# A change to a kernel

A Trainium2 kernel in Tile. Each change is traced through the code before it is run; then its result is given, and at the end why.

## The inputs

From the reference program:

~~~python
D_MODEL = 1024
BATCH = 1
SEQ = 512
DEPTH = 2
MEM_LEN = 256
EPS = 1e-6
NEG_INF = -1e30
FORCE_SCORE = 1e4
CONV_CH = 512
CONV_WIDTH = 31
NSA_HEADS = 8
NSA_KV_GROUPS = 2
NSA_HEAD_DIM = 64
CMP_BLOCK = 32
CMP_STRIDE = 16
CMP_HIDDEN = 256
SLC_BLOCK = 64
N_SELECT = 16
WINDOW = 512
NSA_QBLOCK = 64
MLA_HEADS = 4
Q_RANK = 384
KV_RANK = 256
QK_NOPE = 128
QK_ROPE = 64
V_DIM = 128
ROPE_THETA = 10000.0
ATTN_QBLOCK = 128
REL_BUCKETS = 32
REL_MAX_DIST = 128
XATTN_HEADS = 4
XATTN_HEAD_DIM = 128
FFN_HIDDEN = -(-8 * D_MODEL // (3 * 256)) * 256
IN_SIZES = (2 * CONV_CH, NSA_HEADS * NSA_HEAD_DIM, 6 * NSA_KV_GROUPS * NSA_HEAD_DIM, 3 * NSA_HEADS, Q_RANK, KV_RANK, QK_ROPE, 3 * D_MODEL)
IN_COLS = 2 * CONV_CH + NSA_HEADS * NSA_HEAD_DIM + 6 * NSA_KV_GROUPS * NSA_HEAD_DIM + 3 * NSA_HEADS + Q_RANK + KV_RANK + QK_ROPE + 3 * D_MODEL
kernel_name = 'hybrid_conformer_nsa_mla_block'
~~~

The reference program's inputs, by name, type and shape:

~~~text
x: float32 [1, 512, 1024]
mem: float32 [1, 256, 1024]
positions: int32 [1, 512]
rel_bias: float32 [32, 8]
norm_mix: float32 [2, 1024]
norm_xattn: float32 [2, 1024]
norm_mem: float32 [2, 1024]
norm_ffn: float32 [2, 1024]
norm_final: float32 [1024]
w_in: float32 [2, 1024, 6104]
conv_w: float32 [2, 31, 512]
conv_b: float32 [2, 512]
conv_ln_g: float32 [2, 512]
conv_ln_b: float32 [2, 512]
w_branch_conv: float32 [2, 512, 1024]
cmp_pos_k: float32 [2, 32, 64]
cmp_w1_k: float32 [2, 2048, 256]
cmp_b1_k: float32 [2, 256]
cmp_w2_k: float32 [2, 256, 64]
cmp_pos_v: float32 [2, 32, 64]
cmp_w1_v: float32 [2, 2048, 256]
cmp_b1_v: float32 [2, 256]
cmp_w2_v: float32 [2, 256, 64]
w_branch_nsa: float32 [2, 512, 1024]
mla_norm_q: float32 [2, 384]
mla_norm_kv: float32 [2, 256]
w_uq: float32 [2, 384, 768]
w_ukv: float32 [2, 256, 1024]
w_branch_mla: float32 [2, 512, 1024]
w_out: float32 [2, 1024, 1024]
w_xq: float32 [2, 1024, 512]
w_xkv: float32 [2, 1024, 1024]
w_xo: float32 [2, 512, 1024]
w_gate_up: float32 [2, 1024, 5632]
w_down: float32 [2, 2816, 1024]
~~~

## The kernel

This version passes the check below. Parts that the changes do not touch are left out, as marked.

~~~python
import math
from contextlib import ExitStack
import concourse.bass as bass
import concourse.tile as tile
from concourse import mybir
from concourse._compat import with_exitstack
F32 = mybir.dt.float32
F32R = mybir.dt.float32r
I32 = mybir.dt.int32
AF = mybir.ActivationFunctionType
OP = mybir.AluOpType
PSUM = bass.MemoryType.PSUM
DRAM = bass.MemoryType.DRAM
L = 2
T = 512
D = 1024
NT = T // 128
KD = D // 128
MEM = 256
EPS = 1e-6
NEG = -1e30
CH = 512
TAPS = 31
HEADS = 8
# ... lines 25 to 30 stand in the diff
Z_M = 3032
def pieces(value, bits, n):
    out = []
    for _ in range(n - 1):
        e = math.frexp(value)[1]
        step = 2.0 ** (e - bits)
        part = math.floor(value / step) * step
        out.append(part)
# ... lines 39 to 41 left out
def kernel_body(ctx, tc, x, mem, positions, rel_bias, norm_mix, norm_xattn, norm_mem, norm_ffn, norm_final,
                      w_in, conv_w, conv_b, conv_ln_g, conv_ln_b, w_branch_conv,
                      cmp_pos_k, cmp_w1_k, cmp_b1_k, cmp_w2_k, cmp_pos_v, cmp_w1_v, cmp_b1_v, cmp_w2_v, w_branch_nsa,
                      mla_norm_q, mla_norm_kv, w_uq, w_ukv, w_branch_mla, w_out,
                      w_xq, w_xkv, w_xo, w_gate_up, w_down,
                      c_ident, c_onehot, c_freq, out, dbg=None):
    nc = tc.nc
    cst = ctx.enter_context(tc.tile_pool(name="cst", bufs=1))
    sb = ctx.enter_context(tc.tile_pool(name="sb", bufs=1))
    ps = ctx.enter_context(tc.tile_pool(name="ps", bufs=1, space=PSUM))
    dr = ctx.enter_context(tc.tile_pool(name="dr", bufs=1, space=DRAM))
    BUFS = {"op": 36, "P": 6, "PTh": 2, "PTl": 2, "raw": 2, "wh": 3, "wl": 3, "o8": 1, "u": 2, "ca": 4, "BT": 1,
            "st": 16, "st2": 8, "gB": 1, "vec": 1, "kc": 1, "vc": 1, "g24": 1, "rst": 1, "vT": 1, "gm": 2}
    PBUFS = {"mm": 3, "pv": 1, "s": 2, "t": 2}
    def new(tag, shape=(128, 512), dt=F32, name=None):
        return sb.tile(list(shape), dt, name=name or tag, tag=tag, bufs=BUFS[tag])
    def bank(tag, name=None):
        return ps.tile([128, 512], F32, name=name or f"ps_{tag}", tag=tag, bufs=PBUFS[tag])
    def f(ap):
        return ap.bitcast(F32)
    def mm3(o, lh, ll, rh, rl, start, stop):
        nc.tensor.matmul(o, lh, rh, start=start, stop=False)
        nc.tensor.matmul(o, lh, rl, start=False, stop=False)
        nc.tensor.matmul(o, ll, rh, start=False, stop=stop)
    def hilo(hi, lo, src, scale=None):
        if scale is None:
            nc.scalar.copy(hi, src)
            nc.vector.tensor_tensor(lo, src, f(hi), op=OP.subtract)
        else:
            nc.scalar.activation(hi, src, AF.Copy, scale=scale)
            nc.vector.scalar_tensor_tensor(lo, src, scale, f(hi), op0=OP.mult, op1=OP.subtract)
    def load(parts):
        raw = new("raw", (128, 2048))
        for view, src in parts(raw):
            nc.sync.dma_start(view, src)
        return raw
    def unit(src, shape):
        n = math.prod(shape)
        h = new("wh", (128, 1024), F32R)
        l = new("wl", (128, 1024), F32R)
        names = " ".join("abc"[:len(shape)])
        kw = dict(zip("abc", shape))
        hv = h[:, :n].rearrange(f"p ({names}) -> p {names}", **kw) if len(shape) > 1 else h[:, :n]
        lv = l[:, :n].rearrange(f"p ({names}) -> p {names}", **kw) if len(shape) > 1 else l[:, :n]
        hilo(hv, lv, src)
        return hv, lv
    def unit2(src, shape):
# ... lines 89 to 91 left out
        hilo(v[0], v[1], src)
        return v
    def fm_blocks(w, cols, kt):
        per = 2048 // (kt * 128)
        for i in range(0, len(cols), per):
            c = cols[i:i + per]
            n = len(c)
            def parts(raw):
                rv = raw[:, :kt * n * 128].rearrange("p (k c) -> p k c", k=kt)
                j = 0
                while j < n:
                    e = j + 1
                    while e < n and c[e] == c[e - 1] + 128:
                        e += 1
                    yield (rv[:, :, j * 128:e * 128],
                           w[:, c[j]:c[j] + (e - j) * 128].rearrange("(k p) c -> p k c", p=128))
                    j = e
            raw = load(parts)
# ... lines 110 to 121 stand in the diff
    nc.vector.memset(ones, 1.0)
    mhalf = cst.tile([128, 8], F32, name="mhalf")
    nc.vector.memset(mhalf, -0.5)
    zero1 = cst.tile([128, 1], F32, name="zero1")
    nc.vector.memset(zero1, 0.0)
    for i in range(24):
        w = bank("s")
        nc.tensor.matmul(w[:, 0:128], ones, ones, start=True, stop=True)
    xd = dr.tile([T, D], F32, name="xd")
    vd = dr.tile([HEADS, NBIAS], F32, name="vd")
    hTh = cst.tile([128, KD, T], F32R, name="hTh")
    hTl = cst.tile([128, KD, T], F32R, name="hTl")
    def hx(k):
        return hTh[:, k, :], hTl[:, k, :]
    def rows_bcast(src, n):
        return bass.AP(tensor=src.tensor, offset=src.offset, ap=[[0, 128], [1, n]])
    def load_gain(vec):
        g = new("gB", (128, D))
# ... lines 140 to 160 left out
    def turn(src, n):
        tp = bank("t")
# ... lines 163 to 165 left out
    def norm_to_hT(halves, g, t):
        for i, h in enumerate(norm_rows(halves, g)):
            tp = turn(h, 4).rearrange("p (k c) -> p k c", k=4)
            hilo(hTh[:, 4 * i:4 * i + 4, t * 128:(t + 1) * 128], hTl[:, 4 * i:4 * i + 4, t * 128:(t + 1) * 128], tp)
    def show(name, ap, view=None):
        if dbg is not None and name in dbg:
            dst = dbg[name] if view is None else view(dbg[name])
            nc.sync.dma_start(dst, ap)
# ... lines 174 to 203 left out
    def bias_rows():
# ... lines 205 to 207 left out
        for c0, c1 in ((0, 512), (512, NBIAS)):
            oh = new("ca", name="oh")
# ... lines 210 to 215 left out
    def back(ap, first, step, n):
        return bass.AP(tensor=ap.tensor, offset=ap.offset + first, ap=[list(x) for x in ap.ap[:-1]] + [[-step, n]])
    seen = cst.tile([128, 1], F32, name="seen")
# ... lines 219 to 223 left out
    def tm_gemm(accs, units, ks, kt):
        held = []
        def run(group, t):
            for k, wh, wl in group:
                xh, xl = ks(k)
                xh, xl = xh[:, t * 128:(t + 1) * 128], xl[:, t * 128:(t + 1) * 128]
                o = accs[t][:, 0:wh.shape[-1]]
                nc.tensor.matmul(o, xh, wh, start=k == 0, stop=False)
                nc.tensor.matmul(o, xh, wl, start=False, stop=False)
                nc.tensor.matmul(o, xl, wh, start=False, stop=k == kt - 1)
# ... lines 234 to 255 left out
    def mix(l, x_src, g_mix, x_now, more_x):
        W = w_in[l]
        def tm_load(k0):
            def parts(raw):
                rv = raw[:, :4 * 344].rearrange("p (k c) -> p k c", k=4)
# ... lines 261 to 289 left out
        g24 = new("g24", (128, NT, 24))
        kraw = new("P", name="kraw")
        V = [[new("op", dt=F32R) for g in range(2)] for b in range(2)]
        Vv = [[V[b][g].rearrange("p (j c) -> p j c", j=4) for g in range(2)] for b in range(2)]
# ... lines 294 to 298 left out
        def rope(dst, src, n, t):
            s4 = src.rearrange("p h (q d) -> p h q d", q=2)
            d4 = dst.rearrange("p h (q d) -> p h q d", q=2)
            tmp = new("P", name="rt")
            nc.vector.tensor_tensor(tmp[:, 0:n * 64].rearrange("p (h d) -> p h d", d=32),
                                    src.rearrange("p h (q d) -> p (h q) d", q=2),
                                    cosT[:, t, None, :].to_broadcast([128, 2 * n, 32]), op=OP.mult)
            nc.vector.tensor_tensor(d4[:, :, 0, :], s4[:, :, 1, :],
                                    nsinT[:, t, None, :].to_broadcast([128, n, 32]), op=OP.mult)
            nc.vector.tensor_tensor(d4[:, :, 1, :], s4[:, :, 0, :],
                                    sinT[:, t, None, :].to_broadcast([128, n, 32]), op=OP.mult)
            nc.vector.tensor_tensor(dst, dst, tmp[:, 0:n * 64].rearrange("p (h d) -> p h d", h=n), op=OP.add)
        accs = tm_accs(("mm", "mm", "mm", "pv"))
        for t in tm_gemm(accs, x_units(), hx, KD):
            a = accs[t]
            nc.scalar.activation(g24[:, t, :], a[:, 256:280], AF.Tanh, scale=0.5)
            nc.vector.tensor_scalar(g24[:, t, :], g24[:, t, :], 1.0, 0.5, op0=OP.add, op1=OP.mult)
            for b in range(2):
                for g in range(2):
                    o = b * 128 + g * 64
# ... lines 319 to 328 stand in the diff
            nc.gpsimd.memset(u[:, 0:TAPS - 1], 0.0)
            th = new("ca", name="th")
            nc.scalar.activation(th, p, AF.Tanh, scale=0.5)
            nc.vector.scalar_tensor_tensor(u[:, TAPS - 1:], th, 1.0, pa, op0=OP.add, op1=OP.mult)
            c = new("ca", name="ca")
            us[m] = c
            tc.cur_priority += 100000
            nc.vector.tensor_scalar(c, u[:, 0:T], cw[:, m, 0:1], cb[:, m:m + 1], op0=OP.mult, op1=OP.add)
# ... lines 337 to 342 stand in the diff
        krot = new("P", name="krot")
        for t in range(NT):
            c = slice(t * 64, (t + 1) * 64)
            rope(krot[:, c].rearrange("p (h d) -> p h d", h=1), kraw[:, c].rearrange("p (h d) -> p h d", h=1), 1, t)
        kpe = (new("op", dt=F32R), new("op", dt=F32R))
        tp = bank("t")
        for t in range(NT):
            nc.tensor.transpose(tp[0:64, t * 128:(t + 1) * 128], krot[:, t * 64:(t + 1) * 64], ident)
        stack_k(kpe[0], kpe[1], tp, False)
        conv(1)
# ... lines 353 to 356 left out
        for i, wu in enumerate(fm_blocks(W, [Z_CQ, Z_CQ + 128, Z_CQ + 256, Z_CKV, Z_CKV + 128], KD)):
            p = bank("mm")
            fm_gemm(p, wu, hx, KD)
            q = new("P", name="sq")
# ... lines 361 to 365 left out
            lat.append((new("op", dt=F32R), new("op", dt=F32R)))
            hilo(lat[i][0], lat[i][1], p, gl[:, i:i + 1])
        cqT, ckvT = lat[:3], lat[3:]
        means = bank("mm")
        for i, q in enumerate(sq):
            for t in range(NT):
# ... lines 372 to 374 left out
        nc.vector.tensor_scalar(rst[:, 8:16], means[:, 0:8], EPS, None, op0=OP.add)
        nc.gpsimd.tensor_tensor(rst[:, 0:8], rst[:, 8:16], mhalf, op=OP.pow)
        X = []
        K2 = [[None, None], [None, None]]
        Q2 = [None] * HEADS
        cols = [Z_KC, Z_VC, Z_KS, Z_KW] + [Z_Q + 128 * i for i in range(4)]
        blocks = fm_blocks(W, cols, KD)
        def nsa_block(i):
            wu = next(blocks)
            p = bank("mm")
            fm_gemm(p, wu, hx, KD)
            if i < 2:
                xt = new(("o8", "BT")[i], (128, 16, 2, 64), F32R, name="xt")
                nc.gpsimd.memset(f(xt[:, :, :, 2 * NCMP:]), 0.0)
                for g in range(2):
                    xf = new("u", (128, T + TAPS - 1), name="xf")
                    xv = xf[:, 0:496].rearrange("p (k c) -> p k c", k=16)
                    r = slice(g * 64, g * 64 + 64)
                    for q in range(2):
                        o = slice(q * 64, q * 64 + 64)
                        base = p[r]
                        view = bass.AP(tensor=base.tensor, offset=base.offset + q,
                                       ap=[list(base.ap[0]), [2, 16], [16, NCMP]])
                        nc.vector.tensor_tensor(xv[o], view, pos2[i][o][:, :, None].to_broadcast([64, 16, NCMP]),
                                                op=OP.add)
                    hilo(xt[:, :, 0, g * NCMP:(g + 1) * NCMP], xt[:, :, 1, g * NCMP:(g + 1) * NCMP], xv)
                X.append(xt)
            elif i < 4:
                for g in range(2):
                    K2[i - 2][g] = (new("op", dt=F32R), new("op", dt=F32R))
                    stack_k(K2[i - 2][g][0], K2[i - 2][g][1], p, g == 1)
            else:
                for o in range(2):
                    h = 2 * (i - 4) + o
                    Q2[h] = new("op", dt=F32R)
                    stack_q(Q2[h], p, o == 1, 0.125)
        kc = new("kc", (128, 2, 2, 32), F32R)
        nc.vector.memset(f(kc), 0.0)
        vc = new("vc", (64, 2, 128), F32R)
        nc.vector.memset(f(vc), 0.0)
        def w2_parts(w, reps):
            def parts(raw):
                rv = raw[:, :reps * 128].rearrange("p (k r c) -> p k r c", k=2, r=reps)
                for r in range(reps):
                    yield rv[:, :, r, :], w.rearrange("(k p) c -> p k c", p=128)
            return parts
        nt = 2 * NCMP
        def compress_in(i, p):
            w1 = (cmp_w1_k[l], cmp_w1_v[l])[i]
            xt = X[i]
            for k0 in range(0, 16, 8):
                raw = load(lambda raw: [(raw.rearrange("p (k c) -> p k c", k=8),
                                         w1[k0 * 128:(k0 + 8) * 128, :].rearrange("(k p) c -> p k c", p=128))])
                rv = raw.rearrange("p (k c) -> p k c", k=8)
                for k1 in range(0, 8, 4):
                    wh, wl = unit(rv[:, k1:k1 + 4, :], (4, 256))
                    for k2 in range(4):
                        k = k0 + k1 + k2
                        nc.tensor.matmul(p[:, 0:256], xt[:, k, :, :], wh[:, k2, :], start=k == 0, stop=False)
                        nc.tensor.matmul(p[:, 0:256], xt[:, k, :, :], wl[:, k2, :], start=False, stop=k == 15)
                    yield
        def compress_out(i, p):
            b1 = new("P", name="b1")[0:64, 0:256]
            vec = (cmp_b1_k, cmp_b1_v)[i]
            nc.scalar.dma_start(b1, bass.AP(tensor=vec.tensor, offset=vec[l].offset, ap=[[0, 64], [1, 256]]))
            h1 = new("P", name="h1")[0:64, 0:256]
            u = new("P", name="gu")[0:64, 0:256]
            nc.vector.tensor_tensor(h1[0:nt], p[0:nt, 0:256], b1[0:nt], op=OP.add)
            nc.vector.tensor_tensor(h1[0:nt], h1[0:nt], p[64:64 + nt, 0:256], op=OP.add)
            nc.vector.tensor_tensor(u[0:nt], h1[0:nt], h1[0:nt], op=OP.mult)
            nc.vector.tensor_scalar(u[0:nt], u[0:nt], 0.044715, 1.0, op0=OP.mult, op1=OP.add)
            nc.vector.tensor_tensor(u[0:nt], u[0:nt], h1[0:nt], op=OP.mult)
            nc.scalar.activation(u[0:nt], u[0:nt], AF.Tanh, scale=math.sqrt(2.0 / math.pi))
            nc.vector.scalar_tensor_tensor(h1[0:nt], u[0:nt], 1.0, h1[0:nt], op0=OP.add, op1=OP.mult)
            tp = bank("t")
            for k in range(2):
                nc.tensor.transpose(tp[:, k * 64:k * 64 + nt], h1[0:nt, k * 128:(k + 1) * 128], ident[0:nt, 0:nt])
            hT = new("P", (128, 2, 2, 64), F32R, name="h1T")
            tv = tp[:, 0:128].rearrange("p (k c) -> p k c", k=2)[:, :, 0:nt]
            hilo(hT[:, 0, :, 0:nt], hT[:, 1, :, 0:nt], tv, 0.5)
# ... lines 455 to 499 left out
        for m in range(2):
            tp = bank("mm")
# ... lines 502 to 517 left out
        def scales():
# ... lines 519 to 526 left out
            raw = load(lambda raw: [(raw.rearrange("p (k c) -> p k c", k=2),
                                     w_ukv[l].rearrange("(k p) c -> p k c", p=128))])
            rv = raw.rearrange("p (k h c) -> p k h c", k=2, h=4)
# ... lines 530 to 554 left out
        o_mla = []
# ... lines 556 to 559 left out
        def probabilities(h):
            P = []
            for i in range(NT):
                n = (i + 1) * 128
                q = slice(i * 128, (i + 1) * 128)
                S = bank("s")
# ... lines 566 to 573 left out
                nc.vector.tensor_tensor_reduce(out=p[:, 0:n], in0=o, in1=mask[:, 512 - n:512],
                                               scale=rst[:, 8 + i:9 + i],
# ... lines 576 to 581 left out
        def mixed(h, P):
            pv = bank("pv")
            for j in range(NT):
                tp = bank("t")
# ... lines 586 to 588 left out
                ph, pl = new("PTh", dt=F32R), new("PTl", dt=F32R)
# ... lines 590 to 614 left out
        for _ in cin[0]:
# ... lines 616 to 618 left out
        for _ in cin[1]:
# ... lines 620 to 622 left out
        for _ in cin[0]:
# ... lines 624 to 626 left out
        for _ in cin[1]:
# ... lines 628 to 633 left out
        cT = []
        def conv_stats(ts):
            for t in ts:
                tp = bank("mm")
                for m in range(4):
                    nc.tensor.transpose(tp[:, m * 128:(m + 1) * 128], us[m][:, t * 128:(t + 1) * 128], ident)
                st = new("st2", (128, 8), name="bn")
                mv = new("st2", (128, 8), name="mv")
                nc.vector.bn_stats(st[:, 0:6], tp)
                nc.vector.bn_aggr(mv[:, 0:2], st[:, 0:6])
                nc.vector.tensor_scalar(mv[:, 2:3], mv[:, 1:2], EPS, None, op0=OP.add)
                nc.gpsimd.tensor_tensor(mv[:, 3:4], mv[:, 2:3], mhalf[:, 0:1], op=OP.pow)
                c = new("op", name="cn")
                nc.vector.tensor_scalar(c, tp, mv[:, 0:1], mv[:, 3:4], op0=OP.subtract, op1=OP.mult)
                cn.append(c)
        hb = new("st2", (128, 8), name="hb")
        nc.vector.tensor_scalar(hb[:, 0:4], lg, 0.5, None, op0=OP.mult)
        nc.vector.tensor_scalar(hb[:, 4:8], lb, 0.5, None, op0=OP.mult)
        def conv_swish(ms):
            for m in ms:
                tp = bank("mm")
                for t in range(NT):
                    nc.tensor.transpose(tp[:, t * 128:(t + 1) * 128], cn[t][:, m * 128:(m + 1) * 128], ident)
                y = new("ca", name="cy")
                th = new("u", (128, T + TAPS - 1), name="cth")
                nc.vector.tensor_scalar(y, tp, lg[:, m:m + 1], lb[:, m:m + 1], op0=OP.mult, op1=OP.add)
# ... lines 660 to 783 stand in the diff
                    continue
                nc.vector.scalar_tensor_tensor(gt, gt, 1.0, y, op0=OP.add, op1=OP.mult)
                nc.vector.tensor_tensor(acc[m], acc[m], gt, op=OP.add)
# ... lines 787 to 800 stand in the diff
            raw = load(lambda raw: [(raw.rearrange("p (k c) -> p k c", k=2),
                                     w[k0 * 128:(k0 + 2) * 128, :].rearrange("(k p) c -> p k c", p=128))])
            for k in range(2):
                h, lo = unit(raw[:, k * 1024:(k + 1) * 1024], (1024,))
                yield k0 + k, h, lo
    def residual(acts, kt, w, xs, after, tail=2):
        tags = ("t", "t", "s", "s", "mm", "mm", "mm", "pv")
        accs = [bank(tag) for tag in tags]
        held = []
        def run(group, t):
            for c in range(2):
                for k, wh, wl in group:
                    xh, xl = acts(k)
                    s = slice(t * 128, (t + 1) * 128)
                    o = accs[2 * t + c]
                    r = slice(c * 512, (c + 1) * 512)
                    nc.tensor.matmul(o, xh[:, s], wh[:, r], start=k == 0, stop=False)
                    nc.tensor.matmul(o, xh[:, s], wl[:, r], start=False, stop=False)
                    nc.tensor.matmul(o, xl[:, s], wh[:, r], start=False, stop=k == kt - 1)
# ... lines 820 to 830 left out
    def load_x(src, xs, tiles=range(NT)):
# ... lines 832 to 842 left out
    xs = load_x(xin, [], (0,))
    for l in range(L):
        fin = mix(l, x_src, g_mix, lambda t: xs[t], lambda: l or load_x(xin, xs, (1, 2, 3)))
        xs = load_x(x_src, [])
        gm = load_gain(norm_mem[l])
        mT = [(new("op", dt=F32R), new("op", dt=F32R)) for _ in range(4)]
        for t in range(2):
# ... lines 850 to 854 left out
            for i, h in enumerate(norm_rows(hs, gm)):
                tp = turn(h, 4).rearrange("p (k c) -> p k c", k=4)
# ... lines 857 to 865 left out
        for h, wu in enumerate(fm_blocks(w_xkv[l], [128 * h for h in range(4)], KD)):
# ... lines 867 to 873 left out
        blocks = fm_blocks(w_xq[l], [128 * h for h in range(4)], KD)
# ... lines 875 to 880 left out
        def probabilities(m):
            P = []
            for i in range(NT):
                q = slice(i * 128, (i + 1) * 128)
                S = bank("s")
# ... lines 886 to 894 left out
                for o in range(2):
                    c = slice(o * 256, (o + 1) * 256)
                    nc.scalar.activation(p[:, c], S[:, c], AF.Exp, bias=s[:, 2 + o:3 + o], scale=sc,
                                         accum_out=s[:, 4 + o:5 + o])
# ... lines 899 to 905 left out
        def mixed(m, P):
            for o in range(2):
                h = 2 * m + o
                pv = bank("pv")
                for t in range(2):
                    tp = bank("t")
# ... lines 912 to 914 left out
                    ph, pl = new("ca", dt=F32R, name="phx"), new("ca", dt=F32R, name="plx")
# ... lines 916 to 928 left out
        for k0 in range(0, KD, 4):
            raw = load(lambda raw: [(raw.rearrange("p (k c) -> p k c", k=4),
                                     w_xkv[l][k0 * 128:(k0 + 4) * 128, 512:1024].rearrange("(k p) c -> p k c", p=128))])
            rv = raw.rearrange("p (k c) -> p k c", k=4)
            for k1 in range(0, 4, 2):
                wh, wl = unit(rv[:, k1:k1 + 2, :], (2, 512))
                for k2 in range(2):
                    k = k0 + k1 + k2
                    a, b = mx(k)
                    for t in range(2):
                        s = slice(t * 128, (t + 1) * 128)
                        mm3(pm[t], a[:, s], b[:, s], wh[:, k2, :], wl[:, k2, :], k == 0, k == KD - 1)
        for t in range(2):
            hilo(vx[t][0], vx[t][1], pm[t])
        mixed(0, P0)
        P1 = probabilities(1)
        mixed(1, P1)
        residual(lambda k: ox[k], 4, w_xo[l], xs, lambda t: norm_to_hT(xs[t], g_f, t))
        show(f"xx{l}_0", xs[0][0])
        last = l == L - 1
        g_next = load_gain(norm_final if last else norm_mix[l + 1])
        act = []
        homes = ["op"] * 14 + ["o8"] * 2 + ["BT"] * 2 + ["ca"] * 2 + ["PT"] * 2
        shared = {}
        def act_slots(m):
            home = homes[m]
            if home == "PT":
                return new("PTh", dt=F32R, name="ah"), new("PTl", dt=F32R, name="al")
            if home in ("o8", "BT"):
                i = shared.setdefault(home, [None, 0])
                r = []
                for _ in range(2):
                    if i[0] is None:
                        i[0], i[1] = new(home, (128, 4, 512), F32R, name="a4"), 0
                    r.append(i[0][:, i[1], :])
                    i[1] += 1
                    if i[1] == 4:
                        i[0] = None
                return r
            return new(home, dt=F32R, name="ah"), new(home, dt=F32R, name="al")
        cols = []
        for m in range(0, 22, 2):
            cols += [m * 128, (m + 1) * 128, FFN + m * 128, FFN + (m + 1) * 128]
        pg = {}
        for i, wu in enumerate(fm_blocks(w_gate_up[l], cols, KD)):
            m = 2 * (i // 4) + i % 2
            p = bank("mm")
            fm_gemm(p, wu, hx, KD, ((0, 256), (256, 512)) if i < 6 else ((0, 512),))
            if i % 4 < 2:
                s = new("P", name="sg")
                nc.scalar.activation(s, p, AF.Silu)
                pg[m] = s
            else:
                a = pg[m]
                nc.vector.tensor_tensor(a, a, p, op=OP.mult)
                ah, al = act_slots(m)
                hilo(ah, al, a)
                act.append((ah, al))
# ... lines 987 to 1021 left out
def kernel(**inputs):
# ... lines 1023 to 1028 left out
    arrays, args = {}, []
    given = {name: inputs[name] for name in _INS} | {f"c_{k}": v for k, v in constants().items()}
    for name, a in given.items():
        a = _np.ascontiguousarray(a)
        arrays[f"in_{name}_dram"] = a
        args.append(nc.dram_tensor(f"in_{name}_dram", a.shape, _mybir.dt.from_np(a.dtype), kind="ExternalInput").ap())
    for i, (shape, dtype) in enumerate(_OUTS):
        dt = _mybir.dt.from_np(_np.dtype(dtype))
        args.append(nc.dram_tensor(f"out_{i}_dram", shape, dt, kind="ExternalOutput").ap())
# ... lines 1038 to 1041 left out
~~~

## The check

Each version is built for the chip and then run in the instruction-level simulator with its race detector on. The run must end, and the outputs must be finite and agree with the reference within bounds. A version can fail by a data race, a semaphore race, a deadlock, NaN or inf, wrong values, a read of memory that it has not written, or a refusal by the build. The simulator fills memory that was never written with NaN and refuses most reads of bytes that still belong to an earlier tile. Tile gives a tile its slot at its first write; tiles of one tag take their slots in the order in which the code first writes them, while other ready work may be reordered; a deadlock over slots is found when the kernel is built.

## Change 1, to the kernel above

~~~diff
--- before.py
+++ after.py
@@ -25,6 +25,12 @@
 NCMP = 31
 FFN = 2816
 NBIAS = 640
+C_A = 2
+C_S = 1
+C_T = 2
+C_J = 1
+C_E = 1
+DEPTH = 2
 Z_A, Z_B, Z_Q = 0, 512, 1024
 Z_KC, Z_VC, Z_KS, Z_VS, Z_KW, Z_VW = 1536, 1664, 1792, 1920, 2048, 2176
 Z_G, Z_CQ, Z_CKV, Z_KR = 2304, 2328, 2712, 2968
@@ -110,12 +116,18 @@
             rv = raw[:, :kt * n * 128].rearrange("p (k c) -> p k c", k=kt)
             for j in range(n):
                 yield unit(rv[:, :, j * 128:(j + 1) * 128], (kt, 128))
-    def fm_gemm(o, wu, xs, kt, cols=((0, 512),)):
+    def fm_steps(o, wu, xs, kt, cols=((0, 512),)):
         wh, wl = wu
         for c0, c1 in cols:
             for k in range(kt):
                 xh, xl = xs(k)
                 mm3(o[:, c0:c1], wh[:, k, :], wl[:, k, :], xh[:, c0:c1], xl[:, c0:c1], k == 0, k == kt - 1)
+                yield
+    def run(steps):
+        for _ in steps:
+            pass
+    def fm_gemm(*args):
+        run(fm_steps(*args))
     ident = cst.tile([128, 128], F32, name="ident")
     nc.scalar.dma_start(ident, c_ident)
     ones = cst.tile([128, 128], F32, name="ones")
@@ -319,10 +331,10 @@
                     hilo(Vv[b][g][:, t, 0:64], Vv[b][g][:, t, 64:128], a[:, o:o + 64])
             nc.scalar.copy(kraw[:, t * 64:(t + 1) * 64], a[:, 280:344])
         us = [None] * 4
-        def conv(m):
+        def conv_steps(m):
             for i, wu in enumerate(fm_blocks(W, [Z_A + m * 128, Z_B + m * 128], KD)):
                 p = bank("mm")
-                fm_gemm(p, wu, hx, KD)
+                yield from fm_steps(p, wu, hx, KD)
                 if i == 0:
                     pa = p
             u = new("u", (128, T + TAPS - 1))
@@ -337,6 +349,8 @@
             for j in range(1, TAPS):
                 nc.vector.scalar_tensor_tensor(c, u[:, j:j + T], cw[:, m, j:j + 1], c, op0=OP.mult, op1=OP.add)
             tc.cur_priority -= 100000
+        def conv(m):
+            run(conv_steps(m))
         conv(0)
         if l == 0:
             rotary_tables()
@@ -660,124 +674,43 @@
                 nc.scalar.activation(th[:, 0:T], tp, AF.Tanh, bias=hb[:, 4 + m:5 + m], scale=hb[:, m:m + 1])
                 nc.vector.scalar_tensor_tensor(y, th[:, 0:T], 1.0, y, op0=OP.add, op1=OP.mult)
                 cT.append(y)
-        o_nsa = new("o8", (128, 4, T), name="o_nsa")
-        for g in range(2):
-            BT = new("BT", (128, 4, 512))
-            nc.sync.dma_start(BT, bass.AP(tensor=vd.tensor, offset=vd.offset + 4 * g * NBIAS,
-                                          ap=[[1, 128], [NBIAS, 4], [1, 512]]))
-            for i in (1, 3, 2, 0):
-                n = (i + 1) * 128
-                q = slice(i * 128, (i + 1) * 128)
-                pv = bank("pv")
-                gates = g24[:, i, g * 12:(g + 1) * 12].rearrange("p (h b) -> p h b", b=3)
-                todo = []
-                def add(b, j, ph, pl):
-                    nc.tensor.matmul(pv, Vv[b][g][:, j, :], ph, start=False, stop=False)
-                    nc.tensor.matmul(pv, Vv[b][g][:, j, :], pl, start=False, stop=b == 1 and j == i)
-                nb = 8 * (i + 1) - 1
-                S = bank("s")
-                Sv = S[:, 0:256].rearrange("p (h w c) -> p h w c", h=4, w=2)
-                for h in range(4):
-                    nc.tensor.matmul(Sv[:, h, :, :], Q2[4 * g + h][:, q], kc[:, :, g, :], start=True, stop=True)
-                A = new("P", name="Pc")
-                Av = A[:, 0:128].rearrange("p (h c) -> p h c", h=4)
-                if nb < 32:
-                    nc.gpsimd.memset(A[:, 0:128], 0.0)
-                nc.vector.tensor_tensor(Av[:, :, 0:nb], Sv[:, :, 0, 0:nb], back(BT, 96 + 128 * i, 16, nb), op=OP.add)
-                nc.vector.tensor_tensor(Av[:, :, 0:nb], Av[:, :, 0:nb], Sv[:, :, 1, 0:nb], op=OP.add)
-                m4 = new("st", (128, 8), name="m4")
-                nc.vector.tensor_reduce(m4[:, 0:4], Av[:, :, 0:nb], axis=mybir.AxisListType.X, op=OP.max)
-                nc.vector.tensor_tensor(Av[:, :, 0:nb], Av[:, :, 0:nb],
-                                        m4[:, 0:4, None].to_broadcast([128, 4, nb]), op=OP.subtract)
-                nc.scalar.activation(Av[:, :, 0:nb], Av[:, :, 0:nb], AF.Exp)
-                nc.vector.tensor_reduce(m4[:, 4:8], Av[:, :, 0:nb], axis=mybir.AxisListType.X, op=OP.add)
-                nc.vector.reciprocal(m4[:, 4:8], m4[:, 4:8])
-                nc.vector.tensor_tensor(m4[:, 4:8], m4[:, 4:8], gates[:, :, 0], op=OP.mult)
-                if i == 0:
-                    nc.vector.tensor_scalar(m4[:, 4:8], m4[:, 4:8], seen, None, op0=OP.mult)
-                nc.vector.tensor_tensor(Av[:, :, 0:nb], Av[:, :, 0:nb],
-                                        m4[:, 4:8, None].to_broadcast([128, 4, nb]), op=OP.mult)
-                tp = bank("t")
-                for h in range(4):
-                    nc.tensor.transpose(tp[0:32, h * 128:(h + 1) * 128], Av[:, h, :], ident)
-                pc = new("PTh", dt=F32R)
-                hilo(pc[0:32], pc[32:64], tp[0:32])
-                nc.tensor.matmul(pv, vc[:, g, :], pc[0:64], start=True, stop=False)
-                for b in range(2):
-                    ka, kb = K2[b][g]
-                    s8 = new("st", (128, 8), name="s8")
-                    m8 = new("st", (128, 8), name="m8")
-                    P = []
-                    for h in range(4):
-                        S = bank("s")
-                        nc.tensor.matmul(S[:, 0:n], Q2[4 * g + h][:, q], ka[:, 0:n], start=True, stop=False)
-                        nc.tensor.matmul(S[:, 0:n], Q2[4 * g + h][:, q], kb[:, 0:n], start=False, stop=True)
-                        p = new("P")
-                        nc.vector.tensor_tensor_reduce(out=p[:, 0:n], in0=S[:, 0:n], in1=back(BT[:, h, :], n - 1, 1, n),
-                                                       scale=-1.0, scalar=-NEG, op0=OP.add, op1=OP.min,
-                                                       accum_out=m8[:, h:h + 1])
-                        nc.scalar.activation(p[:, 0:n], p[:, 0:n], AF.Exp, bias=m8[:, h:h + 1], scale=-1.0,
-                                             accum_out=s8[:, h:h + 1])
-                        P.append(p)
-                    nc.vector.reciprocal(s8[:, 4:8], s8[:, 0:4])
-                    nc.vector.tensor_tensor(s8[:, 4:8], s8[:, 4:8], gates[:, :, 1 + b], op=OP.mult)
-                    for h in range(4):
-                        nc.scalar.activation(P[h][:, 0:n], P[h][:, 0:n], AF.Copy, scale=s8[:, 4 + h:5 + h])
-                    for j in range(i + 1):
-                        tp = bank("t")
-                        for h in range(4):
-                            nc.tensor.transpose(tp[:, h * 128:(h + 1) * 128], P[h][:, j * 128:(j + 1) * 128], ident)
-                        ph, pl = new("PTh", dt=F32R), new("PTl", dt=F32R)
-                        hilo(ph, pl, tp)
-                        todo.append((b, j, ph, pl))
-                        if len(todo) > 1:
-                            add(*todo.pop(0))
-                add(*todo.pop(0))
-                half = new("P", name="oh")
-                nc.scalar.copy(half[0:64], pv[64:128])
-                hv = half.rearrange("p (m o c) -> p m o c", m=2, o=2)
-                vv = pv.rearrange("p (m o c) -> p m o c", m=2, o=2)
-                for o in range(2):
-                    nc.vector.tensor_tensor(o_nsa[o * 64:(o + 1) * 64, 2 * g:2 * g + 2, q], vv[0:64, :, o, :],
-                                            hv[0:64, :, o, :], op=OP.add)
-        show(f"o_nsa{l}", o_nsa)
         def split4(src):
             r = []
             for k in range(4):
                 r.append((new("op", dt=F32R), new("op", dt=F32R)))
                 hilo(r[k][0], r[k][1], src[k])
             return r
-        def tanh_gates(b):
-            for wu in fm_blocks(W, [Z_M + b * D + 128 * m for m in range(KD)], KD):
+        acc = []
+        fin = []
+        def merge_steps(b, w, act, between={}):
+            blocks = fm_blocks(W, [Z_M + b * D + 128 * m for m in range(KD)], KD)
+            def gate():
                 p = bank("mm")
-                fm_gemm(p, wu, hx, KD)
+                yield from fm_steps(p, next(blocks), hx, KD)
                 gt = new("gm")
                 nc.scalar.activation(gt, p, AF.Tanh, scale=0.5)
-                yield gt
-        def branch_of(w, act):
-            for c0 in range(0, D, 512):
-                raw = load(lambda raw: [(raw.rearrange("p (k c) -> p k c", k=4),
-                                         w[:, c0:c0 + 512].rearrange("(k p) c -> p k c", p=128))])
-                rv = raw.rearrange("p (k c) -> p k c", k=4)
-                for c in range(0, 512, 256):
-                    wh, wl = unit(rv[:, :, c:c + 256], (4, 256))
-                    for e in range(0, 256, 128):
-                        p = bank("mm")
-                        for k in range(4):
-                            mm3(p, wh[:, k, e:e + 128], wl[:, k, e:e + 128], act[k][0], act[k][1], k == 0, k == 3)
-                        yield p
-        acc = []
-        fin = []
-        def merge(b, w, act, between={}):
-            br = branch_of(w, act)
-            gates = tanh_gates(b)
-            ahead = [next(gates) for _ in range(1)]
+                ahead.append(gt)
+            ahead = []
+            yield from gate()
             for m in range(KD):
                 for f, arg in between.get(m, ()):
                     f(arg)
-                ahead += [g for g in [next(gates, None)] if g is not None]
+                    yield
+                if m + 1 < KD:
+                    yield from gate()
+                if m % 4 == 0:
+                    raw = load(lambda raw: [(raw.rearrange("p (k c) -> p k c", k=4),
+                                             w[:, m * 128:m * 128 + 512].rearrange("(k p) c -> p k c", p=128))])
+                    rv = raw.rearrange("p (k c) -> p k c", k=4)
+                if m % 2 == 0:
+                    c = m % 4 * 128
+                    wh, wl = unit(rv[:, :, c:c + 256], (4, 256))
+                e = m % 2 * 128
+                y = bank("mm")
+                for k in range(4):
+                    mm3(y, wh[:, k, e:e + 128], wl[:, k, e:e + 128], act[k][0], act[k][1], k == 0, k == 3)
+                    yield
                 gt = ahead.pop(0)
-                y = next(br)
                 if b == 2:
                     acc.append(new("op", name="acc"))
                     nc.vector.scalar_tensor_tensor(acc[m], gt, 1.0, y, op0=OP.add, op1=OP.mult)
@@ -787,14 +720,134 @@
                 if b == 1:
                     fin.append((new("op", dt=F32R), new("op", dt=F32R)))
                     hilo(fin[m][0], fin[m][1], acc[m], 0.5)
-        conv(3)
-        merge(2, w_branch_mla[l], o_mla, {4: [(conv_stats, (0,1))], 5: [(conv_stats, (2,3))], 6: [(conv_swish, (0,1))], 7: [(conv_swish, (2,3))]})
-        cS = []
-        for k in range(4):
-            cS.append((new("op", dt=F32R), new("op", dt=F32R)))
-            hilo(cS[k][0], cS[k][1], cT[k], 0.5)
-        merge(0, w_branch_conv[l], cS)
-        merge(1, w_branch_nsa[l], split4([o_nsa[:, k, :] for k in range(4)]))
+        def others():
+            yield from conv_steps(3)
+            yield from merge_steps(2, w_branch_mla[l], o_mla, {4: [(conv_stats, (0,1))], 5: [(conv_stats, (2,3))], 6: [(conv_swish, (0,1))], 7: [(conv_swish, (2,3))]})
+            cS = []
+            for k in range(4):
+                cS.append((new("op", dt=F32R), new("op", dt=F32R)))
+                hilo(cS[k][0], cS[k][1], cT[k], 0.5)
+            yield from merge_steps(0, w_branch_conv[l], cS)
+        o_nsa = new("o8", (128, 4, T), name="o_nsa")
+        tables = {}
+        filler = others()
+        def pump(n):
+            for _ in range(n):
+                next(filler, None)
+        def begin(g, i):
+            if g not in tables:
+                tables[g] = new("BT", (128, 4, 512))
+                nc.sync.dma_start(tables[g], bass.AP(tensor=vd.tensor, offset=vd.offset + 4 * g * NBIAS,
+                                                     ap=[[1, 128], [NBIAS, 4], [1, 512]]))
+            return g24[:, i, g * 12:(g + 1) * 12].rearrange("p (h b) -> p h b", b=3)
+        def compressed(g, i):
+            gates = begin(g, i)
+            BT = tables[g]
+            q = slice(i * 128, (i + 1) * 128)
+            nb = 8 * (i + 1) - 1
+            S = bank("s")
+            Sv = S[:, 0:256].rearrange("p (h w c) -> p h w c", h=4, w=2)
+            for h in range(4):
+                nc.tensor.matmul(Sv[:, h, :, :], Q2[4 * g + h][:, q], kc[:, :, g, :], start=True, stop=True)
+            A = new("P", name="Pc")
+            Av = A[:, 0:128].rearrange("p (h c) -> p h c", h=4)
+            if nb < 32:
+                nc.gpsimd.memset(A[:, 0:128], 0.0)
+            nc.vector.tensor_tensor(Av[:, :, 0:nb], Sv[:, :, 0, 0:nb], back(BT, 96 + 128 * i, 16, nb), op=OP.add)
+            nc.vector.tensor_tensor(Av[:, :, 0:nb], Av[:, :, 0:nb], Sv[:, :, 1, 0:nb], op=OP.add)
+            m4 = new("st", (128, 8), name="m4")
+            nc.vector.tensor_reduce(m4[:, 0:4], Av[:, :, 0:nb], axis=mybir.AxisListType.X, op=OP.max)
+            nc.vector.tensor_tensor(Av[:, :, 0:nb], Av[:, :, 0:nb],
+                                    m4[:, 0:4, None].to_broadcast([128, 4, nb]), op=OP.subtract)
+            nc.scalar.activation(Av[:, :, 0:nb], Av[:, :, 0:nb], AF.Exp)
+            nc.vector.tensor_reduce(m4[:, 4:8], Av[:, :, 0:nb], axis=mybir.AxisListType.X, op=OP.add)
+            nc.vector.reciprocal(m4[:, 4:8], m4[:, 4:8])
+            nc.vector.tensor_tensor(m4[:, 4:8], m4[:, 4:8], gates[:, :, 0], op=OP.mult)
+            if i == 0:
+                nc.vector.tensor_scalar(m4[:, 4:8], m4[:, 4:8], seen, None, op0=OP.mult)
+            nc.vector.tensor_tensor(Av[:, :, 0:nb], Av[:, :, 0:nb],
+                                    m4[:, 4:8, None].to_broadcast([128, 4, nb]), op=OP.mult)
+            pump(C_A)
+            return [Av[:, h, :] for h in range(4)]
+        def probabilities_of(g, i, b):
+            gates = begin(g, i)
+            BT = tables[g]
+            q = slice(i * 128, (i + 1) * 128)
+            n = (i + 1) * 128
+            per = 512 // n
+            ka, kb = K2[b][g]
+            s8 = new("st", (128, 8), name="s8")
+            m8 = new("st", (128, 8), name="m8")
+            P = []
+            for h in range(4):
+                S = bank("s")
+                nc.tensor.matmul(S[:, 0:n], Q2[4 * g + h][:, q], ka[:, 0:n], start=True, stop=False)
+                nc.tensor.matmul(S[:, 0:n], Q2[4 * g + h][:, q], kb[:, 0:n], start=False, stop=True)
+                if h % per == 0:
+                    shared = new("P")
+                p = shared[:, h % per * n:(h % per + 1) * n]
+                nc.vector.tensor_tensor_reduce(out=p, in0=S[:, 0:n], in1=back(BT[:, h, :], n - 1, 1, n),
+                                               scale=-1.0, scalar=-NEG, op0=OP.add, op1=OP.min,
+                                               accum_out=m8[:, h:h + 1])
+                nc.scalar.activation(p, p, AF.Exp, bias=m8[:, h:h + 1], scale=-1.0, accum_out=s8[:, h:h + 1])
+                P.append(p)
+                pump(C_S)
+            nc.vector.reciprocal(s8[:, 4:8], s8[:, 0:4])
+            nc.vector.tensor_tensor(s8[:, 4:8], s8[:, 4:8], gates[:, :, 1 + b], op=OP.mult)
+            for h in range(4):
+                nc.scalar.activation(P[h], P[h], AF.Copy, scale=s8[:, 4 + h:5 + h])
+            return P
+        units = [(g, i, b) for g in range(2) for i in (0, 1, 2, 3) for b in (None, 0, 1)]
+        def ahead_of(u):
+            if u < len(units):
+                g, i, b = units[u]
+                return compressed(g, i) if b is None else probabilities_of(g, i, b)
+        manual = tc.manual_schedule(engines={mybir.EngineType.PE})
+        manual.__enter__()
+        Ps = {k: ahead_of(k) for k in range(DEPTH)}
+        for u, (g, i, b) in enumerate(units):
+            q = slice(i * 128, (i + 1) * 128)
+            Ps[u + DEPTH] = ahead_of(u + DEPTH)
+            P = Ps.pop(u)
+            if b is None:
+                pv = bank("pv")
+                tp = bank("t")
+                for h in range(4):
+                    nc.tensor.transpose(tp[0:32, h * 128:(h + 1) * 128], P[h], ident)
+                pc = new("PTh", dt=F32R)
+                hilo(pc[0:32], pc[32:64], tp[0:32])
+                pump(C_T)
+                nc.tensor.matmul(pv, vc[:, g, :], pc[0:64], start=True, stop=False)
+                continue
+            todo = []
+            def add(j, ph, pl, stop=False):
+                nc.tensor.matmul(pv, Vv[b][g][:, j, :], ph, start=False, stop=False)
+                nc.tensor.matmul(pv, Vv[b][g][:, j, :], pl, start=False, stop=stop)
+            for j in range(i + 1):
+                tp = bank("t")
+                for h in range(4):
+                    nc.tensor.transpose(tp[:, h * 128:(h + 1) * 128], P[h][:, j * 128:(j + 1) * 128], ident)
+                ph, pl = new("PTh", dt=F32R), new("PTl", dt=F32R)
+                hilo(ph, pl, tp)
+                pump(C_J)
+                todo.append((j, ph, pl))
+                if j:
+                    add(*todo.pop(0))
+            pump(C_E)
+            add(*todo.pop(0), b == 1)
+            if b == 0:
+                continue
+            half = new("P", name="oh")
+            nc.scalar.copy(half[0:64], pv[64:128])
+            hv = half.rearrange("p (m o c) -> p m o c", m=2, o=2)
+            vv = pv.rearrange("p (m o c) -> p m o c", m=2, o=2)
+            for o in range(2):
+                nc.vector.tensor_tensor(o_nsa[o * 64:(o + 1) * 64, 2 * g:2 * g + 2, q], vv[0:64, :, o, :],
+                                        hv[0:64, :, o, :], op=OP.add)
+        show(f"o_nsa{l}", o_nsa)
+        print("left", sum(1 for _ in filler))
+        manual.__exit__(None, None, None)
+        run(merge_steps(1, w_branch_nsa[l], split4([o_nsa[:, k, :] for k in range(4)])))
         return fin
     def row_units(w, kt):
         for k0 in range(0, kt, 2):
~~~

### Trace

1. The diff, hunk by hunk.
   - Constants C_A=2, C_S=1, C_T=2, C_J=1, C_E=1, DEPTH=2 are added.
   - `fm_gemm` becomes the generator `fm_steps`, drained by `run`; `conv` becomes `conv_steps` (tags raw, wh, wl, mm, u, ca).
   - The NSA loop is removed from its old place. `tanh_gates`, `branch_of` and `merge` fold into `merge_steps` (gm, mm, op, raw, wh, wl).
   - `others()` chains conv 3, merge 2 and merge 0, and `pump` advances it.
   - A new NSA loop has `compressed`, `probabilities_of` and 24 `units`. Its tags are P, s, t, pv, PTh, PTl, st, BT and o8. It runs inside `tc.manual_schedule(engines={mybir.EngineType.PE})`.
   - `BUFS` and `PBUFS` are not in the diff: "P": 6, "s": 2, "t": 2, "pv": 1, "mm": 3, "st": 16, "PTh"/"PTl": 2.

2. Do the generator forms keep their arguments and names? `fm_gemm(*args)` is called positionally everywhere printed, including the FFN call with its column tuple as the fifth argument. The nested `run(group, t)` in `tm_gemm` and in `residual` is local to each and does not reach `mix`. In `merge_steps` the loop name `f` is local, while `hilo` closes over the outer `f`. `ahead` is assigned before `yield from gate()` runs the body that appends to it. These close.

3. Does `conv_steps` leave the priority shifted at a yield? `tc.cur_priority += 100000` and `-= 100000` both lie after the last `yield from`, with no yield between them. It closes.

4. Is the packed P tile correct? For i=0, n=128 and per=4, so `shared` holds four heads in columns 0:512. For i=1, n=256 and per=2, giving two tiles. For i=2, 512//384=1, giving four tiles. For i=3, also four. Each slice `h % per * n` is written by the reduce before Exp reads it, and the transposes read `P[h][:, j*128:(j+1)*128]` with j<=i, inside n. No unwritten column is read.

5. Is pv correct across units? `pv` is written first by the `pc` matmul with start=True on all 128 partitions, then by adds with start=False. The last add, b=1, has stop=True. The interleaved conv and merge matmuls go to mm banks, so they do not clear the accumulation bits of the pv bank. Fine for values.

6. How many P tiles are live with lookahead two? The tag order of first writes follows the code. Before the loop, units 0 and 1 are built, and iteration u first calls `ahead_of(u + DEPTH)` and only afterwards transposes unit u.
   - For i=0: one tile for compressed, one for b=0, one for b=1. Small.
   - u=3 (0,1,None): unit 3 has 1, unit 4 has 2, unit 5 has 2. Five, with a passing `half` beside them. `half` needs only `pv` and is released by the two adds.
   - u=5 (0,1,1): unit 5 has 2, unit 6 has 1, and unit 7 (i=2, b=0) adds 4. Seven against 6 slots.

7. Does u=5 already stop? The first three tiles of unit 7 take slots. The fourth, h=3, waits for unit 5's first tile. The S matmul for h=3 needs only the s bank of h=1, whose `tensor_tensor_reduce` has its P slot. PE can therefore issue h=3 into its bank, go past it, and reach the transposes of unit 5 while the h=3 reduce waits. Those free both tiles of unit 5. Vector is not in the manual set, so the `hilo` subtract may go ahead of the waiting reduce. u=5 survives.

8. Iteration u=6, (0,2,None). At its start the P tiles in tag order are: unit 6 `Pc` (1), unit 7 (4), and `half` from the end of u=5 (1). That fills all six. `ahead_of(8)` is `probabilities_of(0, 2, 1)`, with four new tiles.
   - h=0: S takes one s bank. The reduce writes the P slot that `half` gives back after its two adds.
   - h=1: S takes the other s bank. The reduce must first-write another P tile. Live are `Pc` of unit 6, four of unit 7 and unit 8's h=0, again six.
   - h=2: `S = bank("s")` reuses h=0's bank after its reduce, so the matmul runs. Its reduce queues behind h=1 in the tag.
   - h=3: the S matmul needs the bank of h=1, which is released only when the h=1 reduce has read it. That reduce has no P slot.

9. What could free a P slot for h=1? `Pc` of unit 6 is last read by `nc.tensor.transpose(tp[0:32, ...], P[h], ident)` in the body of u=6, which is after `Ps[u + DEPTH] = ahead_of(u + DEPTH)`. Unit 7's tiles are last read by transposes in u=7, later still. Every possible release hangs on a PE instruction that follows the h=3 S matmul in program order.

10. Can PE take the transpose before the h=3 matmul? The whole loop sits between `manual.__enter__()` and `manual.__exit__`, naming PE. The evident meaning is that PE keeps the written order, and the staged `pump` calls fit that reading. Then the cycle is: S matmul of h=3, then reduce of h=1 (s bank), then release of `Pc` (P slot), then transpose of unit 6, then S matmul of h=3 (PE order). The freedom of Vector and Scalar does not help, because no instruction of theirs releases a P tile of unit 6 or 7 without PE.

11. Is the count saved by releasing earlier or by another tag? `compressed` returns views of `A`, held until transposed. `PT`, `st` and `ca` do not enter the cycle. The filler's pumped steps use no P tile. The count also recurs at u=9 (i=3), with 1+4+4=9.

12. Other places, briefly. `st` is 16 deep: compressed takes one and each probability unit two, so a lookahead of two keeps about five alive. `BT` has one slot: g=1's table is first written at `ahead_of(12)` in iteration u=10, and unit 11 of g=0 was already built in u=9, so g=0's reads all come earlier. `gm` holds two and `ahead` at most two. Between units mm is held by at most three tiles: in `conv_steps` `pa` and `p`, in `merge_steps` one at a time. None is met before u=6.

13. Weighing. Values, operands and accumulation flags hold where traced. The slot cycle at u=6 follows from six P slots, two s banks and a fixed PE order, independent of timing, and a slot cycle is found at the build. The remaining doubt is how strictly `manual_schedule` fixes PE order. The forecast is a deadlock over P and s slots in the first layer's third query block.

Verdict before the run: it deadlocks (chance of passing: 7 in 100).

### Result

The version deadlocked.

~~~text
DeadlockException: Deadlock detected!
Tile kc_9050 (needed by I-9051, InstMemset from kernel.py::426) is waiting for a slot of tag 'kc' (without tag= or offset=, a tile's tag is its name) of pool 'sb' (bufs=1); all of that tag's slots are held by kc_917.
Tile vc_9052 (needed by I-9053, InstMemset from kernel.py::428) is waiting for a slot of tag 'vc' (without tag= or offset=, a tile's tag is its name) of pool 'sb' (bufs=1); all of that tag's slots are held by vc_919.
Tile gB_4896 (needed by I-4897, InstDMACopy from kernel.py::152) is waiting for a slot of tag 'gB' (without tag= or offset=, a tile's tag is its name) of pool 'sb' (bufs=1); all of that tag's slots are held by gB_4822.
Tile BT_2984 (needed by I-2985, InstDMACopy from kernel.py::740) is waiting for a slot of tag 'BT' (without tag= or offset=, a tile's tag is its name) of pool 'sb' (bufs=1); all of that tag's slots are held by BT_2177.
Tile wh_2870 (needed by I-2872, InstTensorCopy from kernel.py::74) is waiting for a slot of tag 'wh' (without tag= or offset=, a tile's tag is its name) of pool 'sb' (bufs=3); all of that tag's slots are held by wh_2579, wh_2629, wh_2775.
Tile raw_3199 (needed by I-3200, InstDMACopy from kernel.py::82) is waiting for a slot of tag 'raw' (without tag= or offset=, a tile's tag is its name) of pool 'sb' (bufs=2); all of that tag's slots are held by raw_2577, raw_2926.
Tile P_2691 (needed by I-2692, InstCustomDveAnt from kernel.py::789) is waiting for a slot of tag 'P' (without tag= or offset=, a tile's tag is its name) of pool 'sb' (bufs=6); all of that tag's slots are held by P_2594, P_2603, P_2612, P_2621, P_2682, Pc_2531.
Tile ps_s_2706 (needed by I-2707, InstMatmult from kernel.py::784) is waiting for a slot of tag 's' of pool 'ps' (bufs=2); all of that tag's slots are held by ps_s_2688, ps_s_2697.
If the tiles on a line above must be live at the same time, raise bufs= for their tag or give some of them another tag.
[cut]
~~~

## Trying a fix

Step 8 names it: `Pc_2531` is unit 6, `P_2594` to `P_2621` unit 7, `P_2682` unit 8's first head; `P_2691` is h=1, and `ps_s_2706` the matmul of h=3. The repair looks one unit ahead, since more P slots cost SBUF.

~~~diff
--- before.py
+++ after.py
@@ -31,5 +31,5 @@
 C_J = 1
 C_E = 1
-DEPTH = 2
+C_D = 1
 Z_A, Z_B, Z_Q = 0, 512, 1024
 Z_KC, Z_VC, Z_KS, Z_VS, Z_KW, Z_VW = 1536, 1664, 1792, 1920, 2048, 2176
@@ -805,8 +805,8 @@
         manual = tc.manual_schedule(engines={mybir.EngineType.PE})
         manual.__enter__()
-        Ps = {k: ahead_of(k) for k in range(DEPTH)}
+        Ps = {k: ahead_of(k) for k in range(C_D)}
         for u, (g, i, b) in enumerate(units):
             q = slice(i * 128, (i + 1) * 128)
-            Ps[u + DEPTH] = ahead_of(u + DEPTH)
+            Ps[u + C_D] = ahead_of(u + C_D)
             P = Ps.pop(u)
             if b is None:
~~~

From unit 7 to unit 8, four P tiles are held and h=0 and h=1 take the other two. The matmuls of h=2 and h=3 still get both s banks, so TensorE reaches unit 7's transposes and frees its four slots. From unit 6 to unit 7 the count is 1+4 plus `half`, six. The remaining risk is the 36 op slots, now shared by pumped `acc` and `cn` tiles; K2 releases likely suffice. A pass is more likely than not. Chance of passing: 77 in 100.

The patched version passed the check.

The pass confirms that looking one unit ahead breaks the cycle and that no second fault stopped the run; the patched version was not run on a chip. The patch cures the fault for the check. It gives up one unit of the lookahead and keeps the pumped filler and the fixed PE order. The try made no count of the op slots, since some of their uses stand on left-out lines. By the same count a seventh P slot would also break the cycle; its SBUF room is untested.

## Why change 1 failed

The rule comes from the message and the slot counts: a tile waits until a slot of its tag is free, and a fixed engine order must not put the release behind the instruction that waits. Before the change each unit's transposes stood ahead of the next unit's scores, and `tc.manual_schedule` did not fix PE order. The message's lines for kc, vc, gB, BT, wh and raw are likely consequences.

On a chip. The build stops while the instructions are being ordered, so no program exists and nothing reaches a chip.

The trace in hindsight. The forecast was right. Steps 8 to 10 decided it, and the message lists the set of holders that they derived. Step 7's claim that u=5 gets through fits the message, in which all four tiles of unit 7 hold slots. Step 10 inferred the meaning of `manual_schedule` from its name and from the staged `pump` calls; the deadlock bears that reading out.

To carry over. When an engine's order is fixed and later units are built ahead of the instructions that release earlier tiles, count how much of the unit being built the free slots and the banks that feed them can carry. A slot counts as free if it comes back without a later instruction of that engine, as the slot of `half` does. Here one P slot and two score banks carried three heads of four, so PE stopped before the release.
